# A change to a kernel

A Trainium2 kernel in Tile. Each change is traced through the code before it is run; then its result is given, and at the end why.

## The inputs

From the reference program:

~~~python
D_MODEL = 1024
BATCH = 1
SEQ = 256
DEPTH = 1
HEAD_DIM = 64
N_HEADS_A = 8
N_KV_A = 2
GQA_GROUP = N_HEADS_A // N_KV_A
N_HEADS_B = 8
WIDTH_A = N_HEADS_A * HEAD_DIM
WIDTH_B = N_HEADS_B * HEAD_DIM
KV_WIDTH_A = N_KV_A * HEAD_DIM
IN_WIDTH = WIDTH_A + 2 * KV_WIDTH_A + 3 * WIDTH_B
D_FF = 2816
CONV_WIDTH = 3
GRID_W = 64
ROPE_THETA = 10000.0
ROPE_AXIS_DIM = HEAD_DIM // 2
Q_BLOCK = 128
DIL_BLOCK = 64
DILATED_PATTERNS = ((128, 1), (512, 4), (2048, 16))
NORM_EPS = 1e-6
NEG_INF = -1e30
DEPTH_2 = 2
CTX_LEN = 256
ATT_HEADS = 8
ATT_HEAD_DIM = 64
ATT_QK_DIM = ATT_HEADS * 2 * ATT_HEAD_DIM
ATT_V_DIM = ATT_HEADS * 2 * ATT_HEAD_DIM
ROPE_BASE = 10000.0
ROPE_PAIRS = ATT_HEAD_DIM // 4
SSD_D_INNER = 2 * D_MODEL
SSD_HEAD_DIM = 64
SSD_HEADS = SSD_D_INNER // SSD_HEAD_DIM
SSD_GROUPS = 8
SSD_STATE = 128
SSD_CONV = 5
SSD_CHUNK = 128
SSD_CONV_DIM = SSD_D_INNER + 2 * SSD_GROUPS * SSD_STATE
D_FF_2 = 4 * D_MODEL
N_BRANCH = 2
N_MOD = 6
_drawn_inputs = setup_inputs
def setup_inputs(seed=0):
    out = dict(first_inputs(seed))
    for name, value in second_inputs(seed + 1).items():
        if name != "x":
            out[name + "_2"] = value
    return out
def setup_inputs(seed=0):
    import zlib
    import numpy as np
    out = dict(_drawn_inputs(seed))
    spreads = {}
    factors = {'conv_b': 4.52,
     'norm_mix_g_2': 4.553,
     'conv_b_2': 8.0,
     'ssd_d_2': 8.0,
     'ssd_norm_g_2': 7.683,
     'lambda_q1_2': 4.79,
     'lambda_k1_2': 8.0,
     'lambda_q2_2': 8.0,
     'lambda_k2_2': 8.0,
     'attn_subln_g_2': 8.0}
    for name, (base, spread) in spreads.items():
        noise = np.random.default_rng([zlib.crc32(name.encode()), seed]).standard_normal(out[name].shape)
        drawn = base * np.exp(spread * noise) if base else spread * noise
        out[name] = __import__('jax').numpy.asarray(drawn.astype(out[name].dtype))
    for name, factor in factors.items():
        out[name] = (out[name] * factor).astype(out[name].dtype)
    return out
~~~

## The kernel

This version passes the check below. Parts that the changes do not touch are left out, as marked.

~~~python
import math
from contextlib import ExitStack
from itertools import islice
import numpy as np
import concourse.bacc as bacc
import concourse.bass as bass
import concourse.tile as tile
from concourse import mybir
from concourse.bass_utils import run_bass_kernel_spmd
F32 = mybir.dt.float32
F32R = mybir.dt.float32r
I32 = mybir.dt.int32
# ... lines 13 to 18 left out
P = 128
SEGS = (slice(256, 512), slice(0, 256))
EPS = 1e-6
ADD, SUB, MUL, MIN, MAX = ALU.add, ALU.subtract, ALU.mult, ALU.min, ALU.max
# ... lines 23 to 45 left out
def bmid(ap, n):
    p, w = ap.shape
    return ap.rearrange("p (o w) -> p o w", o=1).broadcast_to([p, n, w])
def blast(ap, n):
    p, w = ap.shape
# ... lines 51 to 56 stand in the diff
    ([("ga", 0), ("ga", 1), ("ga", 2), ("ga", 3), ("gs", 0)],
     [[("ao", 0)], [("ao", 1)], [("ao", 2)], [("ao", 3)], [("gs", 1)], [], [("gs", 2)], [("gs", 3)]]),
)
class Stream:
    def __init__(self, gen, carry=False):
        self.gen, self.credit, self.carry = gen, 0, carry
    def run(self, columns):
        self.credit = columns + (self.credit if self.carry else 0)
        while self.credit > 0:
            n = next(self.gen, None)
            if n is None:
                break
            self.credit -= n
class Build:
    def __init__(self, tc, aps, es, stop=None):
        self.tc, self.nc, self.a, self.es, self.stop = tc, tc.nc, aps, es, stop
        self.pin = False
    def pool(self, name, bufs=1, space=None, reuse=None, side=None):
        kw = {} if side is None else {"side": side}
        if space is not None:
            kw["space"] = space
        if reuse:
            kw["reuse_waits"] = reuse
        return self.tc.tile_pool(name=name, bufs=bufs, **kw)
    def wload(self, src, nk=8, cols=256):
        nc = self.nc
        raw = self.wraw.tile([P, 8, 256], F32, tag="raw", name="raw")
        nc.sync.dma_start(raw[:, :nk, :cols], src)
        w = []
        for c in range(0, cols, 128):
            hi = self.whl.tile([P, 8, 128], F32R, tag="whi", name="whi")
            lo = self.whl.tile([P, 8, 128], F32R, tag="wlo", name="wlo")
            r = raw[:, :nk, c:c + 128]
            h = hi[:, :nk, :]
            nc.scalar.copy(h, r)
            nc.vector.tensor_tensor(out=lo[:, :nk, :], in0=r, in1=h.bitcast(F32), op=SUB)
            w.append((hi, lo))
        return w
    def wloadB(self, src, pool, bufs):
        nc = self.nc
        raw = self.wraw.tile([P, 8, 256], F32, tag="raw", name="raw")
# ... lines 98 to 105 left out
    def mmA_g(self, out, w, m, x, tok, nk=8, k0=0, start=True, stop=True):
        whi, wlo = w[m]
        xhi, xlo = x
        for k in range(nk):
            a, b = whi[:, k, :], wlo[:, k, :]
            xh, xl = xhi(k0 + k, tok), xlo(k0 + k, tok)
            self.mmul(out, a, xh, start=start and k == 0, stop=False)
            self.mmul(out, a, xl, start=False, stop=False)
            self.mmul(out, b, xh, start=False, stop=stop and k == nk - 1)
            yield 3 * (tok.stop - tok.start)
# ... lines 116 to 127 left out
        for _ in self.mm2_g(*args, **kw):
            pass
    def mmA(self, *args, **kw):
        for _ in self.mmA_g(*args, **kw):
            pass
    def mmH_g(self, out, w, m, x, segs, **kw):
        for t in segs:
            yield from self.mmA_g(out[:, t], w, m, x, t, **kw)
    def mmH(self, *args, **kw):
        for _ in self.mmH_g(*args, **kw):
            pass
    def mmB_g(self, out, w, x, tok, ks=range(8), start=True):
        whi, wlo = w
# ... lines 141 to 149 left out
        for _ in self.mmB_g(*args, **kw):
# ... lines 151 to 164 left out
        for _ in range(3):
# ... lines 166 to 169 left out
    def fnorm(self, src, kts, n, dim, pool):
        nc = self.nc
        acc = pool.tile([P, n], F32, tag="sqa", name="sqa")
        for i, k in enumerate(kts):
            if i == 0:
                nc.scalar.activation(out=acc, in_=src(k), func=AF.Square)
            else:
                sq = pool.tile([P, n], F32, tag="sq", name="sq", bufs=2)
                nc.scalar.activation(out=sq, in_=src(k), func=AF.Square)
                nc.vector.tensor_tensor(out=acc, in0=acc, in1=sq, op=ADD)
        return self.rstd([acc], n, dim, pool)
    def rstd(self, accs, n, dim, pool, between=None):
        nc = self.nc
        nt = n // P
        ps = self.psC.tile([P, 512], F32, tag="C", name="psn")
        for t in range(nt):
            for i, acc in enumerate(accs):
                self.mmul(ps[:, t:t + 1], acc[:, t * P:(t + 1) * P], self.one1[:, :1], start=i == 0, stop=i == len(accs) - 1,
                          skip_group_check=True)
        v = pool.tile([P, nt], F32, tag=f"nv{nt}", name="nv")
        nc.vector.tensor_scalar(out=v, in0=ps[:, :nt], scalar1=1.0 / dim, scalar2=EPS, op0=MUL, op1=ADD)
        ti = pool.tile([P, nt], F32, tag=f"nti{nt}", name="nti")
        y = pool.tile([P, nt], F32, tag=f"nty{nt}", name="nty")
        nc.vector.tensor_scalar(out=ti.bitcast(I32), in0=v.bitcast(I32), scalar1=1, scalar2=None,
                                op0=ALU.arith_shift_right)
        nc.vector.tensor_scalar(out=y.bitcast(I32), in0=ti.bitcast(I32), scalar1=-1.0,
                                scalar2=float(0x5F3759DF), op0=MUL, op1=ADD)
        for c in (-3.0, -12.0, -768.0):
            for t in range(nt):
                o = slice(t, t + 1)
                nc.vector.tensor_scalar(out=ti[:, o], in0=y[:, o], scalar1=y[:, o], scalar2=v[:, o], op0=MUL, op1=MUL)
            for t in range(nt):
                o = slice(t, t + 1)
                nc.vector.scalar_tensor_tensor(out=y[:, o], in0=ti[:, o], scalar=c, in1=y[:, o], op0=ADD, op1=MUL)
        dg = pool.tile([P, n], F32, tag=f"ndg{nt}", name="ndg")
        pr = self.psC.tile([P, 512], F32, tag="C", name="psr")
        if between:
            between()
        for t in range(nt):
            o = slice(t * P, (t + 1) * P)
            self.last = nc.vector.tensor_scalar(out=dg[:, o], in0=self.con("ident"), scalar1=y[:, t:t + 1], scalar2=-1.0 / 8192,
                                                op0=MUL, op1=MUL).ins
            self.mmul(pr[:, o], self.one1, dg[:, o], start=True, stop=True)
        return pr[:, :n]
    def vec(self, k, i=0, n=None):
        o = VEC_O[k] + i
        return self.vecs[:, o:o + (VEC_W[k] if n is None else n)]
# ... lines 217 to 219 left out
    def con(self, k):
        o = CON_O[k]
        return self.cons[:, o:o + CON_W[k]]
    def setup(self):
        nc, a, es = self.nc, self.a, self.es
        cp = self.cp = es.enter_context(self.pool("const"))
        self.wraw = es.enter_context(self.pool("wraw", 3))
        self.hp = es.enter_context(self.pool("hp"))
        self.dr = es.enter_context(self.pool("dr", space=DRAM))
        self.mm = es.enter_context(self.pool("mm", 3, space=PSUM))
        self.psA = es.enter_context(self.pool("psA", 2, space=PSUM))
        self.psB = es.enter_context(self.pool("psB", 1, space=PSUM))
        self.psC = es.enter_context(self.pool("psC", 1, space=PSUM))
        self.psD = es.enter_context(self.pool("psD", 1, space=PSUM))
        self.cons = cp.tile([P, CON_N], F32, name="cons")
        self.vecs = cp.tile([P, VEC_N], F32, name="vecs")
        self.one1 = cp.tile([P, P], F32, name="one1")
        nc.vector.memset(self.one1, 1.0)
    def hview(self, hi, lo):
        return (lambda k, t: hi[:, k, t], lambda k, t: lo[:, k, t])
    def transpose(self, out, in_):
        n = in_.shape[0]
        i = self.nc.tensor.transpose(out, in_, self.con("ident")[:n, :n])
        if self.pin:
            self.tc.keep_in_program_order(i)
    def mmul(self, *args, **kw):
        i = self.nc.tensor.matmul(*args, **kw)
        if self.pin:
            self.tc.keep_in_program_order(i)
    def ada_start(self, wk):
        nc, a, cp = self.nc, self.a, self.cp
# ... lines 251 to 262 left out
        self.mod = [cp.tile([P, 48, 2], F32, name=f"mod{l}") for l in range(2)]
    def ada(self, l, j, pool):
        for _ in self.ada_g(l, j, pool, (self.psD, "D")):
# ... lines 266 to 269 left out
        raw = pool.tile([P, 8, 256], F32, tag="araw", name="araw", bufs=2)
# ... lines 271 to 275 left out
        ps = psum[0].tile([P, 512], F32, tag=psum[1], name="psada")
# ... lines 277 to 298 left out
    def modcoef(self, l, which, g, col):
        nc = self.nc
        t = self.cp.tile([P, 8], F32, tag=f"A{which}{col}", name="Acoef")
        nc.vector.scalar_tensor_tensor(out=t, in0=self.mod[l][:, which * 8:which * 8 + 8, col], scalar=1.0,
                                       in1=g, op0=ADD, op1=MUL)
        return t
    def block1(self, xl, xc):
        nc, a = self.nc, self.a
        S = 256
        tk = slice(0, S)
        self.pin = True
# ... lines 310 to 317 left out
            raw = self.wraw.tile([P, 8, 256], F32, tag="raw", name="raw")
# ... lines 319 to 324 left out
            pskv = self.mm.tile([P, 512], F32, tag="mm", name="pskv")
# ... lines 326 to 342 left out
                    sq = wa.tile([P, S], F32, tag="sq", name="sq", bufs=2)
# ... lines 344 to 361 left out
                gs = wa.tile([P, 2, 64], F32, name="gs" + nm)
# ... lines 363 to 370 left out
            qT = {nm: wa.tile([P, n, S], F32, name="T" + nm) for nm, n in (("qa", 4), ("qb", 4), ("kb", 4), ("ka", 2))}
# ... lines 372 to 402 left out
                ps = self.mm.tile([P, 512], F32, tag="mm", name="psqk")
# ... lines 404 to 410 left out
                pt = self.mm.tile([P, 512], F32, tag="mm", name="ptq")
# ... lines 412 to 464 left out
                ps = self.psA.tile([P, 512], F32, tag="A", name="pss")
# ... lines 466 to 485 left out
                pt = self.psB.tile([P, 512], F32, tag="B", name="ptp")
# ... lines 487 to 538 left out
                    pso[c] = self.mm.tile([P, 512], F32, tag="mm", name="psx")
# ... lines 540 to 587 left out
            self.whl = self.es.enter_context(self.pool("whl", 4, reuse="tile"))
# ... lines 589 to 605 left out
                    ps = self.mm.tile([P, 512], F32, tag="mm", name="psx")
                    for m in range(2):
                        if c == 3 and m == 1:
                            ps1 = self.mm.tile([P, 512], F32, tag="mm", name="psx")
# ... lines 610 to 630 left out
            def between():
                for _ in ad:
                    pass
# ... lines 634 to 638 left out
        with ExitStack() as es:
            wk = es.enter_context(self.pool("ffn", reuse="tile"))
# ... lines 641 to 643 left out
            hx = self.hview(hhi, hlo)
# ... lines 645 to 652 left out
            for m in range(22):
                w = self.wload(a["w_up"][m]) if m > 1 else ups[m]
                ps = self.mm.tile([P, 512], F32, tag="mm", name="psu")
# ... lines 656 to 662 left out
                for i, u in enumerate(us):
                    ci = 2 * m + i
                    y = wk.tile([P, S], F32, tag=f"cy{i}", name="cy", bufs=4)
                    nc.scalar.activation(out=y, in_=u, func=AF.Identity, scale=self.v1("cw", 44 + ci, 1),
                                         bias=self.v1("cb", ci, 1))
# ... lines 668 to 671 left out
                    ys.append(y)
# ... lines 673 to 675 left out
                if m in (4, 9, 14, 19):
                    self.ada(0, NADA + 1 + m // 5, wk)
# ... lines 678 to 683 stand in the diff
                    w = self.wload(a["w_down"][c, :, k0:k0 + nk, :], nk=nk)
                    for m in range(2):
# ... lines 686 to 694 stand in the diff
        xa = wk.tile([P, 8, n], F32, tag="araw", name="xa", bufs=2)
        r = self.fnorm(lambda k: x[:, k, :], range(8), n, 1024, wk)
        for k in range(8):
            nc.vector.tensor_scalar(out=xa[:, k, :], in0=x[:, k, :], scalar1=A[:, k:k + 1], scalar2=None, op0=MUL)
        for k in range(8):
            t, h = xa[:, k, :], hi[:, k, t0:t0 + n]
            nc.vector.tensor_tensor(out=t, in0=t, in1=r, op=MUL)
            nc.scalar.activation(out=h, in_=t, func=AF.Identity, bias=B(k))
            nc.vector.scalar_tensor_tensor(out=lo[:, k, t0:t0 + n], in0=t, scalar=B(k), in1=h.bitcast(F32), op0=ADD, op1=SUB)
# ... lines 704 to 773 stand in the diff
        att = []
        with ExitStack() as es:
            wk = es.enter_context(self.pool("att", reuse="tile"))
# ... lines 777 to 801 left out
            lat, ctx = slice(0, 256), slice(256, 512)
            def v_g(p, t2s):
# ... lines 804 to 806 left out
                for t2 in t2s:
                    ps = self.mm.tile([P, 512], F32, tag="mm", name="psv2")
                    for t in range(2):
                        tt = 2 * t2 + t
# ... lines 811 to 817 stand in the diff
                def put_k(src, t):
                    for c in range(2):
                        for o in (c, 1 - c):
                            nc.scalar.copy(khh[c][half(o), t], src[half(c)])
                        nc.vector.tensor_tensor(out=klo[half(c), t], in0=src[half(c)], in1=khh[c][half(c), t].bitcast(F32), op=SUB)
                def put_q(src, t):
                    for c in range(2):
# ... lines 825 to 832 stand in the diff
                ps = self.mm.tile([P, 512], F32, tag="mm", name="psq2")
                yield from self.mmA_g(ps[:, :NQ], w, 0, hx, slice(0, NQ))
                qr = rope(ps[:, lat])
                if not lat_only:
                    put_q(ps[:, ctx], ctx)
                put_q(qr, lat)
# ... lines 839 to 849 left out
            def scores(h, us):
# ... lines 851 to 858 left out
                for c in range(2):
                    ps = self.psA.tile([P, 512], F32, tag="A", name="pss2")
# ... lines 861 to 868 left out
                    for i, u in enumerate(us):
                        nc.scalar.activation(out=pt_[:, i * kw:(i + 1) * kw], in_=ps[:, i * kw:(i + 1) * kw], func=AF.Exp,
                                             scale=0.125, bias=mx[:, i:i + 1], accum_out=sm[:, c, u:u + 1])
# ... lines 872 to 882 left out
                pb = self.psB.tile([P, 512], F32, tag="B", name="ptp2")
# ... lines 884 to 912 left out
            def headout(h, o2):
                pb = self.psD.tile([P, 512], F32, tag="D", name="pto2")
                for u in range(nu):
                    self.transpose(pb[:, u * 128:(u + 1) * 128], o2[:, u, :])
                if not lat_only or h % 2 == 0:
                    head["o"] = (self.op.tile([P, 512], F32R, tag="op", name="ahi"), self.op.tile([P, 512], F32R, tag="op", name="alo"))
                ohi, olo = head["o"]
                o = slice((h % 2) * 256, (h % 2) * 256 + 256) if lat_only else slice(0, 512)
                ahi, alo = ohi[:, o], olo[:, o]
# ... lines 922 to 932 stand in the diff
            n, prs, pts, done = len(units), {}, {}, None
            for i in range(n + 2):
                if i < n:
                    h, us = units[i]
# ... lines 937 to 942 stand in the diff
                    done = None
                if i > 1:
# ... lines 945 to 948 left out
                bg.run(step)
                if 0 < i <= n:
                    pts[i - 1] = turn(prs.pop(i - 1))
                bg.run(step)
# ... lines 953 to 959 stand in the diff
        tq = slice(0, NQ)
        ax = (lambda k, t: att[k][0][:, t], lambda k, t: att[k][1][:, t])
        ths = []
        if saved:
            for m in range(2 * NQ // 512):
                th = wk.tile([P, 512], F32, tag="th", name="th", bufs=2)
                nc.sync.dma_start(self.cols(th, NQ), self.rows(self.t2d, c, m, NQ))
                ths.append(th)
# ... lines 968 to 973 left out
                ps = self.mm.tile([P, 512], F32, tag="mm", name="psao")
# ... lines 975 to 981 left out
    def cols(self, t, NQ):
        return t.rearrange("p (o t) -> p o t", t=NQ)
    def gate_g(self, l, g, hx, NQ, c, wk, tags, ths, dst):
        nc = self.nc
        tq = slice(0, NQ)
# ... lines 987 to 990 left out
                ps = self.mm.tile([P, 512], F32, tag="mm", name="ps" + g)
# ... lines 992 to 998 left out
    def fill_g(self, l, jobs, hx, att, NQ, wk, tags=("th", "th")):
# ... lines 1000 to 1004 left out
    def ssd(self, l, hx, NQ, att):
        nc, a = self.nc, self.a
        lat_only = NQ == 256
        tq = slice(0, NQ)
# ... lines 1009 to 1011 left out
        with ExitStack() as es:
# ... lines 1013 to 1034 left out
                ps = self.mm.tile([P, 512], F32, tag="mm", name="psB")
                yield from self.mmA_g(ps, w, 0, hx, slice(0, 512))
                conv(ps, 512, 16 + g, BT)
                ps = self.mm.tile([P, 512], F32, tag="mm", name="psC")
# ... lines 1039 to 1044 left out
                    ps = self.mm.tile([P, 512], F32, tag="mm", name="psxs")
# ... lines 1046 to 1054 left out
                        ps = self.mm.tile([P, 512], F32, tag="mm", name="psz")
# ... lines 1056 to 1062 left out
            for _ in front_g(0):
                pass
            def products(g, us):
                if g < 7:
                    yield from front_g(g + 1)
                yield from z_g(g, us)
                yield from self.fill_g(l, PLAN[l][1][g], hx, att, NQ, wk)
                if g == 7:
# ... lines 1071 to 1077 stand in the diff
                bg = Stream(products(g, us))
                total = 48 * NQ + (24 * (1536 + NQ) if g < 7 else 0) + 48 * NQ * sum(2 if j == "o" else 1 for j, _ in PLAN[l][1][g])
                if g == 7:
# ... lines 1081 to 1083 left out
                bg.run(step)
                pb = self.psB.tile([P, 512], F32, tag="B", name="ptB")
# ... lines 1086 to 1101 left out
                    pb = self.psB.tile([P, 512], F32, tag="B", name="ptx")
# ... lines 1103 to 1120 left out
                        ps = self.psD.tile([P, 512], F32, tag="D", name="psst")
# ... lines 1122 to 1161 left out
                        py_[0] = self.psA.tile([P, 512], F32, tag="A", name="psy").rearrange("p (j t) -> p j t", j=2)
# ... lines 1163 to 1245 left out
            self.pso = [self.mm.tile([P, 512], F32, tag="mm", name="psso") for _ in range(NQ // 256)]
        outs = [self.pso[m * NQ // 512][:, m * NQ % 512:m * NQ % 512 + NQ] for m in range(2)]
        yx = (lambda k, t: ys[k][0][:, t], lambda k, t: ys[k][1][:, t])
        yield from self.mm2_g(outs, w, yx, slice(0, NQ), k0=8 * kh, start=i == 0, stop=i == 1)
# ... lines 1250 to 1254 left out
    def merge_mlp(self, l, hx, ys, NQ, xsrc, es_x, es_op):
        nc, a = self.nc, self.a
        last = l == 1
        tq = slice(0, NQ)
        cols = range(NQ // 256)
        lat, ctx = slice(0, 256), slice(256, 512)
        xp = es_x.enter_context(self.pool(f"x{l + 1}", reuse="tile", side="right"))
        ea = ExitStack()
        ar = ea.enter_context(self.pool("ar", reuse="tile", side="right"))
# ... lines 1264 to 1272 stand in the diff
                for kt in range(8):
                    t = wk.tile([P, 512], F32, tag="yr", name="yr", bufs=3)
                    nc.sync.dma_start(t, self.yd[kt])
# ... lines 1276 to 1278 left out
            xs = []
            for c in range(4):
                th = thg[:, 2 * c:2 * c + 2, :]
                t2 = [wk.tile([P, 512], F32, tag="t2", name="t2", bufs=3) for _ in range(NQ // 256)]
# ... lines 1283 to 1310 left out
            for k in range(8):
                mh = self.op.tile([P, 512], F32R, tag="op", name="mh")
                ml = self.op.tile([P, 512], F32R, tag="op", name="ml")
                self.split(mh[:, tq], ml[:, tq], thg[:, k, :])
                ms.append((mh, ml))
            mx = (lambda k, t: ms[k][0][:, t], lambda k, t: ms[k][1][:, t])
            m2 = self.cp.tile([P, 8, 2], F32, tag="m2", name="m2")
            nc.vector.tensor_scalar(out=m2, in0=self.mod[l][:, 16:24, :], scalar1=0.5, scalar2=None, op0=MUL)
            h = self.new_h()
            A = [self.modcoef(l, 4, self.vec(f"nmlp{l}"), col) for col in cols]
            B = lambda col, k, n=1: self.mod[l][:, 24 + k:24 + k + n, col]
# ... lines 1322 to 1327 stand in the diff
                t = slice(256 * col, 256 * col + 256)
                ps = self.mm.tile([P, 512], F32, tag="mm", name="pso")
                yield from self.mm2_g([ps[:, :256], ps[:, 256:]], w2[c], mx, t)
                x2 = xs[col][:, 2 * c:2 * c + 2, :]
                for m in range(2):
# ... lines 1333 to 1369 stand in the diff
                nc.vector.tensor_tensor(out=h[1][:, :, 256:258], in0=blast(B(0, 0, 8), 2), in1=h[0][:, :, 256:258].bitcast(F32), op=SUB)
                for c in range(4):
                    run(o2_g(c, 0))
            else:
                for job in ((0, 1), (0, 0), (1, 1), (1, 0), (2, 1), (3, 1)):
# ... lines 1375 to 1383 stand in the diff
            wk = es.enter_context(self.pool("mlp", reuse="tile"))
            hx = self.hview(*h)
            hid = {}
# ... lines 1387 to 1391 left out
            def up1(c, t, w):
                ps = self.mm.tile([P, 512], F32, tag="mm", name="psm1")
                self.mm2([ps[:, :256], ps[:, 256:]], w, hx, t)
                u = wk.tile([P, 512], F32, tag="rl", name="rl", bufs=2)
                nc.scalar.activation(out=u, in_=ps, func=AF.Relu)
                nc.vector.tensor_tensor(out=u, in0=u, in1=u, op=MUL)
                for m in range(2):
                    hidden(2 * c + m, t, u[:, m * 256:m * 256 + 256])
            def lift(c, m, ps):
                u = wk.tile([P, 256], F32, tag="rl", name="rl", bufs=2)
# ... lines 1402 to 1411 left out
                        ps = self.mm.tile([P, 512], F32, tag="mm", name="psm1")
# ... lines 1413 to 1417 left out
                            u = wk.tile([P, NQ], F32, tag="rl", name="rl", bufs=2)
# ... lines 1419 to 1424 left out
            def down(q, toks):
                for c in range(4):
                    w = self.wload(a["w_m2"][l, c, q])
                    for m in range(2):
                        k = 2 * c + m
                        ps = self.mm.tile([P, 512], F32, tag="mm", name="psm2")
                        self.mmA(ps[:, toks], w, m, dx, toks, k0=8 * q)
                        for col in cols:
                            t = slice(col * 256, (col + 1) * 256)
                            if t.start >= toks.start and t.stop <= toks.stop:
# ... lines 1435 to 1447 stand in the diff
                    for m in range(2):
                        lift(c, m, pss[c][m])
# ... lines 1450 to 1457 stand in the diff
                run(ad)
            self.pin = False
            up(range(2, 4))
# ... lines 1461 to 1481 stand in the diff
            d = self.dr.tile([P, 8, 256], F32, tag=f"xd{l}{col}", name=f"xd{l}{col}")
# ... lines 1483 to 1494 stand in the diff
        nc, a = self.nc, self.a
        self.setup()
        ex = ExitStack()
        xp = ex.enter_context(self.pool("x0", side="right"))
        xl = xp.tile([P, 8, 256], F32, name="xl")
# ... lines 1500 to 1523 stand in the diff
    row = lambda v: np.broadcast_to(np.asarray(v, np.float32).reshape(1, -1), (P, np.asarray(v).size))
    out = np.zeros((P, VEC_N), np.float32)
# ... lines 1526 to 1564 left out
    ar = (tok // 64).astype(np.float32)[:, None] * inv
    ac = (tok % 64).astype(np.float32)[:, None] * inv
# ... lines 1567 to 1589 left out
def wtile(w, cols=256):
# ... lines 1591 to 1599 left out
    cols = np.concatenate([64 * np.arange(10)[:, None] + ROPE1, np.arange(640, 2304).reshape(-1, 64)])
# ... lines 1601 to 1609 left out
    q, k, v, z, xs, B, C, dt, ga, gs = (w[:, :, a:b] for a, b in (
        (0, 1024), (1024, 2048), (2048, 3072), (3072, 5120), (5120, 7168), (7168, 8192), (8192, 9216),
        (9216, 9280), (9280, 10304), (10304, 11328)))
    pair = lambda x, y: np.stack([x.reshape(1024, 8, 128), y.reshape(1024, 8, 128)], 2).reshape(1024, 2048)
    d["w_qk"] = L(lambda l: wtile(pair(q[l], k[l])))
# ... lines 1615 to 1618 left out
    d["w_dt"] = L(lambda l: wtile(np.concatenate([dt[l], np.zeros((1024, 64), np.float32)], 1), 128)[0])
# ... lines 1620 to 1639 left out
~~~

## The check

Each version is built for the chip and then run in the instruction-level simulator with its race detector on. The run must end, and the outputs must be finite and agree with the reference within bounds. A version can fail by a data race, a semaphore race, a deadlock, NaN or inf, wrong values, a read of memory that it has not written, or a refusal by the build. The simulator fills memory that was never written with NaN and refuses most reads of bytes that still belong to an earlier tile. Tile gives a tile its slot at its first write; tiles of one tag take their slots in the order in which the code first writes them, while other ready work may be reordered; a deadlock over slots is found when the kernel is built. The race detector takes semaphore waits and drains, with what follows from them, as order. Queue order serves between TensorE's matmuls and transposes, except in the row-tile case below; on another engine it does not order a compute instruction's write after an earlier compute instruction's read, whatever the distance. It also counts as data races, when nothing orders them, two engines on one PSUM bank and 32-partition quadrant, reads included; two matmuls from different row tiles of one tiling mode into one bank and quadrant; and two Pool instructions in which different Q7 cores both read or both write the same 16 partitions, the cores being counted from each operand's start partition. A wait on an engine's compute instruction covers its earlier compute instructions. Most reads of SBUF or PSUM bytes last written under another tensor's name are refused, padding included.

## Change 1, to the kernel above

~~~diff
--- before.py
+++ after.py
@@ -51,6 +51,7 @@
     return ap.rearrange("p (w o) -> p w o", o=1).broadcast_to([p, w, n])
 ROPE1 = np.arange(64).reshape(2, 2, 16).transpose(1, 0, 2).reshape(-1)
 B1_STEP = [7] * 12 + [3.2] * 6
+DT_STEP = (1, 4, 5, 6)
 NADA = 4
 PLAN = (
     ([("gs", 0), ("gs", 1), ("gs", 2)], [[("o", 0)], [("o", 1)], [("o", 2)], [("o", 3)], [], [], [], [("gs", 3)]]),
@@ -678,6 +679,8 @@
             gx = self.hview(ghi, glo)
             h0 = self.new_h()
             self.mix_h(0, xc, 1, wk, h0)
+            accs, A = [], self.modcoef(0, 1, self.vec("nmix0"), 0)
+            xa = wk.tile([P, 8, 256], F32, tag="araw", name="xa", bufs=2)
             for c in range(4):
                 ps = [self.mm.tile([P, 512], F32, tag="mm", name=f"psd{m}") for m in range(2)]
                 for k0, nk in ((0, 8), (8, 8), (16, 6)):
@@ -686,9 +689,11 @@
                         self.mmA(ps[m][:, :S], w, m, gx, tk, nk=nk, k0=k0, start=k0 == 0, stop=k0 == 16)
                 for m in range(2):
                     nc.vector.tensor_tensor(out=xl[:, 2 * c + m, :], in0=ps[m][:, :S], in1=xl[:, 2 * c + m, :], op=ADD)
+                self.settle(xl[:, 2 * c:2 * c + 2, :], c, accs, lambda c: wk.tile([P, 512], F32, tag=f"sq{c % 3}", name="sqx"), xa, A)
                 if c < 3:
                     self.ada(0, NADA + 5 + c, wk)
-        return h0
+            first = self.lead(0, h0, accs, xa)
+        return h0, first
     def modulated(self, wk, x, t0, A, B, hi, lo):
         nc = self.nc
         n = 256
@@ -704,70 +709,112 @@
     def mix_h(self, l, x, col, wk, h):
         A = self.modcoef(l, 1, self.vec(f"nmix{l}"), col)
         self.modulated(wk, x, 256 * col, A, lambda k: self.mod[l][:, k, col:col + 1], *h)
+    def settle(self, x2, c, accs, tile, xa=None, A=None):
+        nc = self.nc
+        sq = tile(c).rearrange("p (m t) -> p m t", m=2)
+        nc.scalar.activation(out=sq, in_=x2, func=AF.Square)
+        if c in (1, 2):
+            nc.vector.tensor_tensor(out=accs[0], in0=accs[0], in1=sq, op=ADD)
+        else:
+            accs.append(sq)
+        for m in range(2 if xa is not None else 0):
+            k = 2 * c + m
+            nc.vector.tensor_scalar(out=xa[:, k, :], in0=x2[:, m], scalar1=A[:, k:k + 1], scalar2=None, op0=MUL)
+    def norm(self, accs, between=None):
+        return self.rstd([s[:, m] for s in accs for m in range(2)], 256, 1024, self.cp, between)
+    def apply(self, xa, r, B, h, t0):
+        nc = self.nc
+        for k in range(8):
+            t, o = xa[:, k, :], slice(t0, t0 + 256)
+            hh = h[0][:, k, o]
+            nc.vector.tensor_tensor(out=t, in0=t, in1=r, op=MUL)
+            nc.scalar.activation(out=hh, in_=t, func=AF.Identity, bias=B(k))
+            nc.vector.scalar_tensor_tensor(out=h[1][:, k, o], in0=t, scalar=B(k), in1=hh.bitcast(F32), op0=ADD, op1=SUB)
+    def run_g(self, g, n=99):
+        for _ in islice(g, n):
+            pass
+    def lead(self, l, h, accs, xa):
+        self.pin = True
+        hx = self.hview(*h)
+        lat, ctx = SEGS[1], SEGS[0]
+        wd = self.wload(self.a["w_dt"][l], cols=128)
+        wq = self.wload(self.a["w_qk"][l, 0])
+        pd = self.mm.tile([P, 512], F32, tag="mm", name="psdt")
+        pk = self.mm.tile([P, 512], F32, tag="mm", name="psk2")
+        part = lambda t: (self.mmA_g(pd[:, t], wd, 0, hx, t), self.mmA_g(pk[:, t], wq, 1, hx, t))
+        gd, gk = part(ctx)
+        def between():
+            self.run_g(gd)
+            self.run_g(gk, 5)
+        r = self.norm(accs, between)
+        self.apply(xa, r, lambda k: self.mod[l][:, k, 0:1], h, 0)
+        self.run_g(gk)
+        for _ in zip(*part(lat)):
+            pass
+        return pd, pk, wq
     def new_h(self):
         return (self.hp.tile([P, 8, 512], F32R, tag="hhi", name="hhi"), self.hp.tile([P, 8, 512], F32R, tag="hlo", name="hlo"))
-    def dt_part(self, l, hx, lat_only):
-        nc, a = self.nc, self.a
-        with ExitStack() as es:
-            wk = es.enter_context(self.pool("dtw", reuse="tile"))
-            w = self.wload(a["w_dt"][l], cols=128)
-            ps = self.mm.tile([P, 512], F32, tag="mm", name="psdt")
-            self.mmH(ps, w, 0, hx, SEGS)
-            T = lambda n: wk.tile([64, 512], F32, name=n)
-            v, e, w1, q, dtT = T("dv"), T("de"), T("dw"), T("dq"), T("dtT")
-            nc.scalar.activation(out=v, in_=ps[:64], func=AF.Identity, bias=self.vec(f"dtb{l}")[:64])
-            nc.vector.scalar_tensor_tensor(out=e, in0=v, scalar=-1.0, in1=v, op0=MUL, op1=MAX)
-            nc.scalar.activation(out=e, in_=e, func=AF.Exp, scale=-1.0)
-            nc.vector.tensor_scalar(out=w1, in0=e, scalar1=2.0, scalar2=None, op0=ADD)
-            nc.vector.reciprocal(out=w1, in_=w1)
-            nc.vector.tensor_tensor(out=e, in0=e, in1=w1, op=MUL)
-            nc.vector.tensor_tensor(out=w1, in0=e, in1=e, op=MUL)
-            nc.vector.tensor_scalar(out=q, in0=w1, scalar1=1.0 / 19, scalar2=None, op0=MUL)
-            for j in (17, 15, 13, 11, 9, 7, 5, 3):
-                nc.vector.scalar_tensor_tensor(out=q, in0=q, scalar=1.0 / j, in1=w1, op0=ADD, op1=MUL)
-            nc.vector.scalar_tensor_tensor(out=q, in0=q, scalar=1.0, in1=e, op0=ADD, op1=MUL)
-            nc.vector.tensor_scalar(out=v, in0=v, scalar1=0.0, scalar2=None, op0=MAX)
-            nc.vector.scalar_tensor_tensor(out=dtT, in0=q, scalar=2.0, in1=v, op0=MUL, op1=ADD)
-            an = wk.tile([64, 1], F32, name="an")
-            nc.scalar.activation(out=an, in_=self.vec(f"alog{l}")[:64], func=AF.Exp)
-            nc.vector.tensor_scalar(out=an, in0=an, scalar1=-1.0, scalar2=None, op0=MUL)
-            daT = e
-            nc.vector.tensor_scalar(out=daT, in0=dtT, scalar1=an, scalar2=None, op0=MUL)
-            cp = self.cp
-            R4 = lambda n: cp.tile([P, 4, 64], F32, tag=n, name=n)
-            self.dt_tok, self.dk, self.dec, self.cs_tok = R4("dttok"), R4("dk"), R4("dec"), R4("cstok")
-            da_tok = wk.tile([P, 4, 64], F32, name="datok")
-            pt = self.psB.tile([P, 512], F32, tag="B", name="ptdt")
-            for c in range(4):
-                self.transpose(pt[:, c * 64:(c + 1) * 64], dtT[:, c * 128:(c + 1) * 128])
-            for c in range(4):
-                self.transpose(pt[:, 256 + c * 64:256 + (c + 1) * 64], daT[:, c * 128:(c + 1) * 128])
-            nc.vector.tensor_copy(self.dt_tok, pt[:, :256].rearrange("p (c h) -> p c h", c=4))
-            nc.vector.tensor_copy(da_tok, pt[:, 256:].rearrange("p (c h) -> p c h", c=4))
-            pc = self.psD.tile([P, 512], F32, tag="D", name="pscs")
-            for c in range(4):
-                for d, m in enumerate(("mf", "mb")):
-                    self.mmul(pc[32 * d:32 * d + 32, c * 128:(c + 1) * 128], da_tok[:, c, 32 * d:32 * d + 32],
-                                     self.con(m), start=True, stop=True, skip_group_check=True)
-            csT = wk.tile([64, 4, 128], F32, name="csT")
-            nc.vector.tensor_copy(csT, pc[:64].rearrange("p (c l) -> p c l", c=4))
-            self.csd = self.dr.tile([4, 64, 128], F32, tag=f"csd{l}", name=f"csd{l}")
-            nc.sync.dma_start(self.csd.rearrange("c h l -> h c l"), csT)
-            pt = self.psB.tile([P, 512], F32, tag="B", name="ptcs")
-            for c in range(4):
-                self.transpose(pt[:, c * 64:(c + 1) * 64], csT[:, c, :])
-            nc.vector.tensor_copy(self.cs_tok, pt[:, :256].rearrange("p (c h) -> p c h", c=4))
-            pd = self.psD.tile([P, 512], F32, tag="D", name="psdec")
-            self.mmul(pd[:, :256], self.one1, da_tok.rearrange("p c h -> p (c h)"), start=True, stop=True)
-            p3 = pd[:, :256].rearrange("p (c h) -> p c h", c=4)
-            nc.scalar.activation(out=self.dec, in_=p3, func=AF.Exp)
-            nc.vector.tensor_tensor(out=self.dk, in0=p3, in1=self.cs_tok, op=SUB)
-            nc.scalar.activation(out=self.dk, in_=self.dk, func=AF.Exp)
-            nc.vector.tensor_tensor(out=self.dk, in0=self.dk, in1=self.dt_tok, op=MUL)
-            if lat_only:
-                for c, o, h in ((2, 3, slice(0, 32)), (3, 2, slice(32, 64))):
-                    nc.vector.tensor_tensor(out=self.dk[:, c, h], in0=self.dk[:, c, h], in1=self.dec[:, o, h], op=MUL)
-    def attention(self, l, hx, NQ):
+    def dt_g(self, l, ps, lat_only):
+        nc = self.nc
+        T = lambda n: self.op.tile([P, 512], F32R, tag="op", name=n).bitcast(F32)[:64]
+        v, e, w1, q, dtT = T("dv"), T("de"), T("dw"), T("dq"), T("dtT")
+        nc.scalar.activation(out=v, in_=ps[:64], func=AF.Identity, bias=self.vec(f"dtb{l}")[:64])
+        yield
+        nc.vector.scalar_tensor_tensor(out=e, in0=v, scalar=-1.0, in1=v, op0=MUL, op1=MAX)
+        nc.scalar.activation(out=e, in_=e, func=AF.Exp, scale=-1.0)
+        nc.vector.tensor_scalar(out=w1, in0=e, scalar1=2.0, scalar2=None, op0=ADD)
+        nc.vector.reciprocal(out=w1, in_=w1)
+        nc.vector.tensor_tensor(out=e, in0=e, in1=w1, op=MUL)
+        nc.vector.tensor_tensor(out=w1, in0=e, in1=e, op=MUL)
+        nc.vector.tensor_scalar(out=q, in0=w1, scalar1=1.0 / 19, scalar2=None, op0=MUL)
+        for j in (17, 15, 13, 11, 9, 7, 5, 3):
+            nc.vector.scalar_tensor_tensor(out=q, in0=q, scalar=1.0 / j, in1=w1, op0=ADD, op1=MUL)
+        nc.vector.scalar_tensor_tensor(out=q, in0=q, scalar=1.0, in1=e, op0=ADD, op1=MUL)
+        nc.vector.tensor_scalar(out=v, in0=v, scalar1=0.0, scalar2=None, op0=MAX)
+        nc.vector.scalar_tensor_tensor(out=dtT, in0=q, scalar=2.0, in1=v, op0=MUL, op1=ADD)
+        an = self.cp.tile([64, 1], F32, tag="an", name="an")
+        nc.scalar.activation(out=an, in_=self.vec(f"alog{l}")[:64], func=AF.Exp)
+        nc.vector.tensor_scalar(out=an, in0=an, scalar1=-1.0, scalar2=None, op0=MUL)
+        daT = e
+        nc.vector.tensor_scalar(out=daT, in0=dtT, scalar1=an, scalar2=None, op0=MUL)
+        cp = self.cp
+        R4 = lambda n: cp.tile([P, 4, 64], F32, tag=n, name=n)
+        self.dt_tok, self.dk, self.dec, self.cs_tok = R4("dttok"), R4("dk"), R4("dec"), R4("cstok")
+        da_tok = self.op.tile([P, 512], F32R, tag="op", name="datok").bitcast(F32)[:, :256].rearrange("p (c h) -> p c h", c=4)
+        yield
+        pt = self.psB.tile([P, 512], F32, tag="B", name="ptdt")
+        for c in range(4):
+            self.transpose(pt[:, c * 64:(c + 1) * 64], dtT[:, c * 128:(c + 1) * 128])
+        for c in range(4):
+            self.transpose(pt[:, 256 + c * 64:256 + (c + 1) * 64], daT[:, c * 128:(c + 1) * 128])
+        nc.vector.tensor_copy(self.dt_tok, pt[:, :256].rearrange("p (c h) -> p c h", c=4))
+        nc.vector.tensor_copy(da_tok, pt[:, 256:].rearrange("p (c h) -> p c h", c=4))
+        yield
+        pc = self.psD.tile([P, 512], F32, tag="D", name="pscs")
+        for c in range(4):
+            for d, m in enumerate(("mf", "mb")):
+                self.mmul(pc[32 * d:32 * d + 32, c * 128:(c + 1) * 128], da_tok[:, c, 32 * d:32 * d + 32],
+                                 self.con(m), start=True, stop=True, skip_group_check=True)
+        csT = T("csT").rearrange("p (c l) -> p c l", c=4)
+        nc.vector.tensor_copy(csT, pc[:64].rearrange("p (c l) -> p c l", c=4))
+        self.csd = self.dr.tile([4, 64, 128], F32, tag=f"csd{l}", name=f"csd{l}")
+        nc.sync.dma_start(self.csd.rearrange("c h l -> h c l"), csT)
+        yield
+        pt = self.psB.tile([P, 512], F32, tag="B", name="ptcs")
+        for c in range(4):
+            self.transpose(pt[:, c * 64:(c + 1) * 64], csT[:, c, :])
+        nc.vector.tensor_copy(self.cs_tok, pt[:, :256].rearrange("p (c h) -> p c h", c=4))
+        pd = self.psD.tile([P, 512], F32, tag="D", name="psdec")
+        self.mmul(pd[:, :256], self.one1, da_tok.rearrange("p c h -> p (c h)"), start=True, stop=True)
+        p3 = pd[:, :256].rearrange("p (c h) -> p c h", c=4)
+        nc.scalar.activation(out=self.dec, in_=p3, func=AF.Exp)
+        nc.vector.tensor_tensor(out=self.dk, in0=p3, in1=self.cs_tok, op=SUB)
+        nc.scalar.activation(out=self.dk, in_=self.dk, func=AF.Exp)
+        nc.vector.tensor_tensor(out=self.dk, in0=self.dk, in1=self.dt_tok, op=MUL)
+        if lat_only:
+            for c, o, h in ((2, 3, slice(0, 32)), (3, 2, slice(32, 64))):
+                nc.vector.tensor_tensor(out=self.dk[:, c, h], in0=self.dk[:, c, h], in1=self.dec[:, o, h], op=MUL)
+    def attention(self, l, hx, NQ, psd, psk, wq):
         nc, a = self.nc, self.a
         lat_only = NQ == 256
         lam_init = 0.8 - 0.6 * math.exp(-0.3 * l)
@@ -811,7 +858,7 @@
                         yield from self.mmB_g(ps[:, t * 256:(t + 1) * 256], w, hx, slice(tt * 128, (tt + 1) * 128))
                     nc.scalar.copy(V[:, 2 * t2:2 * t2 + 2, :], ps.rearrange("p (a b) -> p a b", a=2))
             def qk_g(h):
-                w = self.wload(a["w_qk"][l, h])
+                w = self.wload(a["w_qk"][l, h]) if h else wq
                 khh = [wk.tile([P, 512], F32R, tag=f"khh{c}", name="khh", bufs=2) for c in range(2)]
                 klo = wk.tile([P, 512], F32R, tag="klo", name="klo", bufs=2)
                 qhl = [wk.tile([P, NQ], F32R, tag=f"qhl{c}", name="qhl", bufs=2) for c in range(2)]
@@ -825,8 +872,11 @@
                         nc.scalar.copy(qhl[c][half(c), t], src[half(c)])
                         nc.vector.tensor_tensor(out=qhl[c][half(1 - c), t], in0=src[half(c)],
                                                 in1=qhl[c][half(c), t].bitcast(F32), op=SUB)
-                ps = self.mm.tile([P, 512], F32, tag="mm", name="psk2")
-                yield from self.mmH_g(ps, w, 1, hx, SEGS if h == 0 else (slice(0, 512),))
+                if h:
+                    ps = self.mm.tile([P, 512], F32, tag="mm", name="psk2")
+                    yield from self.mmA_g(ps, w, 1, hx, slice(0, 512))
+                else:
+                    ps = psk
                 kr = rope(ps[:, lat])
                 put_k(ps[:, ctx], ctx)
                 put_k(kr, lat)
@@ -922,11 +972,12 @@
                 nc.scalar.activation(out=ahi, in_=pb[:, :NQ], func=AF.Identity, scale=gsub)
                 nc.vector.scalar_tensor_tensor(out=alo, in0=pb[:, :NQ], scalar=gsub, in1=ahi.bitcast(F32), op0=MUL, op1=SUB)
                 att.append((ahi, alo))
+            dt = self.dt_g(l, psd, lat_only)
+            next(dt)
             for _ in qk_g(0):
                 pass
             for _ in v_g(0, (1, 0)):
                 pass
-            self.pin = True
             bg = Stream(products())
             step = (24 * 512 * 2 + 24 * NQ) / (3 * len(groups))
             units = [(h, us) for h in range(8) for us in groups]
@@ -937,6 +988,8 @@
                     while h not in qk:
                         bg.run(256)
                     prs[i] = scores(h, us)
+                if i in DT_STEP:
+                    next(dt, None)
                 bg.run(step)
                 if done is not None:
                     headout(*done)
@@ -953,7 +1006,6 @@
             bg.run(2 * step)
             headout(*done)
             bg.run(1e9)
-            self.pin = False
         return att
     def att_out_g(self, l, hx, att, NQ, c, wk, saved):
         nc, a = self.nc, self.a
@@ -1071,7 +1123,6 @@
                     self.so = self.so_g(l, ys, NQ, 0, 0)
                     for _ in range(6):
                         yield next(self.so)
-            self.pin = True
             nch = 2 if lat_only else 4
             for g in range(8):
                 us = []
@@ -1264,9 +1315,7 @@
         with ExitStack() as es:
             wk = es.enter_context(self.pool("mg", reuse="tile"))
             thg = wk.tile([P, 8, NQ], F32, name="thg")
-            def run(g, n=99):
-                for _ in islice(g, n):
-                    pass
+            run = self.run_g
             if self.yd is not None:
                 yh = self.hp.tile([P, 8, 512], F32R, tag="hhi", name="yh")
                 yl = self.hp.tile([P, 8, 512], F32R, tag="hlo", name="yl")
@@ -1322,6 +1371,12 @@
             w2 = {}
             accs = {col: [] for col in cols}
             xa = [None if last else ar.tile([P, 8, 256], F32, tag="araw", name="xa", bufs=2) for _ in cols]
+            def sqt(c, col):
+                if c == 0:
+                    return (wk if col else ar).tile([P, 512], F32, tag="yr" if col else "sqf", name="sqf", bufs=3 if col else 1)
+                if c < 3 or col:
+                    return wk.tile([P, 512], F32, tag="t2", name="sqt", bufs=3)
+                return ar.tile([P, 512], F32, tag="sql", name="sql")
             def o2_g(c, col):
                 if c not in w2:
                     w2[c] = self.wload(a["w_o2"][l, c])
@@ -1333,37 +1388,13 @@
                     k = 2 * c + m
                     nc.vector.scalar_tensor_tensor(out=x2[:, m], in0=ps[:, m * 256:m * 256 + 256], scalar=m2[:, k, col:col + 1],
                                                    in1=x2[:, m], op0=MUL, op1=ADD)
-                ac = accs[col]
-                if c == 0:
-                    sq = (wk if col else ar).tile([P, 512], F32, tag="yr" if col else "sqf", name="sqf", bufs=3 if col else 1)
-                elif c < 3 or col:
-                    sq = wk.tile([P, 512], F32, tag="t2", name="sqt", bufs=3)
-                else:
-                    sq = ar.tile([P, 512], F32, tag="sql", name="sql")
-                sq = sq.rearrange("p (m t) -> p m t", m=2)
-                nc.scalar.activation(out=sq, in_=x2, func=AF.Square)
-                if c in (1, 2):
-                    nc.vector.tensor_tensor(out=ac[0], in0=ac[0], in1=sq, op=ADD)
-                else:
-                    ac.append(sq)
-                for m in range(2):
+                self.settle(x2, c, accs[col], lambda c: sqt(c, col), xa[col], A[col])
+                for m in range(2 if last else 0):
                     k = 2 * c + m
-                    if last:
-                        hh = h[0][:, k, :256]
-                        nc.scalar.activation(out=hh, in_=x2[:, m], func=AF.Identity, scale=A[0][:, k:k + 1])
-                        nc.vector.scalar_tensor_tensor(out=h[1][:, k, :256], in0=x2[:, m], scalar=A[0][:, k:k + 1],
-                                                       in1=hh.bitcast(F32), op0=MUL, op1=SUB)
-                    else:
-                        nc.vector.tensor_scalar(out=xa[col][:, k, :], in0=x2[:, m], scalar1=A[col][:, k:k + 1], scalar2=None, op0=MUL)
-            def norm(col, between):
-                return self.rstd([s[:, m] for s in accs[col] for m in range(2)], 256, 1024, self.cp, between)
-            def apply(col, r):
-                for k in range(8):
-                    t, o = xa[col][:, k, :], slice(256 * col, 256 * col + 256)
-                    hh = h[0][:, k, o]
-                    nc.vector.tensor_tensor(out=t, in0=t, in1=r, op=MUL)
-                    nc.scalar.activation(out=hh, in_=t, func=AF.Identity, bias=B(col, k))
-                    nc.vector.scalar_tensor_tensor(out=h[1][:, k, o], in0=t, scalar=B(col, k), in1=hh.bitcast(F32), op0=ADD, op1=SUB)
+                    hh = h[0][:, k, :256]
+                    nc.scalar.activation(out=hh, in_=x2[:, m], func=AF.Identity, scale=A[0][:, k:k + 1])
+                    nc.vector.scalar_tensor_tensor(out=h[1][:, k, :256], in0=x2[:, m], scalar=A[0][:, k:k + 1],
+                                                   in1=hh.bitcast(F32), op0=MUL, op1=SUB)
             w1 = []
             if last:
                 nc.vector.tensor_copy(h[0][:, :, 256:258], blast(B(0, 0, 8), 2))
@@ -1375,9 +1406,9 @@
                     run(o2_g(*job))
                 g = o2_g(2, 0)
                 run(g, 4)
-                r = norm(1, lambda: run(g))
+                r = self.norm(accs[1], lambda: run(g))
                 w1 = [self.wload(a["w_m1"][l, 0])]
-                apply(1, r)
+                self.apply(xa[1], r, lambda k: B(1, k), h, 256)
                 run(o2_g(3, 0))
         es_op.close()
         with ExitStack() as es:
@@ -1435,13 +1466,21 @@
                                 nc.vector.scalar_tensor_tensor(
                                     out=xs[col][:, k, :], in0=ps[:, t], scalar=self.mod[l][:, 40 + k, col:col + 1],
                                     in1=xs[col][:, k, :], op0=MUL, op1=ADD)
+                    if q == 3 and toks.start == 0:
+                        self.settle(xs[0][:, 2 * c:2 * c + 2, :], c, sums, sq3, xo, Ao)
+            def sq3(c):
+                if c in (0, 3):
+                    return ar.tile([P, 512], F32, tag="sqf" if c == 0 else "sql", name="sq3")
+                return wk.tile([P, 512], F32, tag="rl", name="sq3", bufs=2)
+            sums = []
+            Ao = self.vec("fin") if last else self.modcoef(1, 1, self.vec("nmix1"), 0)
             w1 += [self.wload(a["w_m1"][l, c]) for c in range(len(w1), 2)]
             if last:
                 pss = [[self.mm.tile([P, 512], F32, tag="mm", name="psm1") for m in range(2)],
                        [self.psA.tile([P, 512], F32, tag="A", name="psm1") for m in range(2)]]
                 gs = [self.mm2_g([p[:, :258] for p in pss[c]], w1[c], hx, slice(0, 258)) for c in range(2)]
                 run(gs[0])
-                r = norm(0, lambda: run(gs[1]))
+                r = self.norm(accs[0], lambda: run(gs[1]))
                 rs = wk.tile([P, 256], F32, name="rs")
                 nc.scalar.copy(rs, r)
                 for c in range(2):
@@ -1450,8 +1489,8 @@
             else:
                 up1(0, ctx, w1[0])
                 ad = self.ada_g(1, 0, ar, (self.psD, "D"), raws=[self.ada_load1(1, 0, ar)])
-                r = norm(0, lambda: up1(1, ctx, w1[1]))
-                apply(0, r)
+                r = self.norm(accs[0], lambda: up1(1, ctx, w1[1]))
+                self.apply(xa[0], r, lambda k: B(0, k), h, 0)
                 run(ad, 2)
                 up1(0, lat, w1[0])
                 up1(1, lat, w1[1])
@@ -1461,21 +1500,26 @@
             for q in range(1, 4):
                 up(range(4 * q, 4 * q + 4))
                 down(q - 1, tq)
+            if not last:
+                down(3, ctx)
+                h = self.new_h()
+                self.mix_h(1, xs[1], 1, ar, h)
+            xo = ar.tile([P, 8, 256], F32, tag="araw", name="xo", bufs=1 if last else 2)
+            down(3, lat)
             if last:
-                down(3, tq)
-                ea.close()
-                return xs, None
-            down(3, ctx)
-            h = self.new_h()
-            self.mix_h(1, xs[1], 1, ar, h)
-            down(3, lat)
+                r = self.norm(sums)
+                for q in range(4):
+                    o = xo[:, 2 * q:2 * q + 2, :]
+                    nc.vector.tensor_tensor(out=o, in0=o, in1=bmid(r, 2), op=MUL)
+                    nc.sync.dma_start(a["out"][:, 2 * q:2 * q + 2, :], o)
+                first = None
+            else:
+                first = self.lead(1, h, sums, xo)
             ea.close()
-        return xs, h
-    def layer(self, l, xs, h, es_x, es_new):
+        return xs, h, first
+    def layer(self, l, xs, h, first, es_x, es_new):
         nc = self.nc
         NQ = 512 if l == 0 else 256
-        with ExitStack() as es:
-            self.mix_h(l, xs[0], 0, es.enter_context(self.pool("ph", reuse="tile")), h)
         hx = self.hview(*h)
         xsrc = []
         for col in range(NQ // 256):
@@ -1483,12 +1527,11 @@
             nc.sync.dma_start(d, xs[col])
             xsrc.append(d)
         es_x.close()
-        self.dt_part(l, hx, NQ == 256)
         eo = ExitStack()
         self.op = eo.enter_context(self.pool("op", 16, reuse="tile"))
         self.t2d = self.dr.tile([8, P, NQ], F32, tag=f"t2d{l}", name=f"t2d{l}")
         self.gsd = self.dr.tile([8, P, NQ], F32, tag=f"gsd{l}", name=f"gsd{l}")
-        att = self.attention(l, hx, NQ)
+        att = self.attention(l, hx, NQ, *first)
         ys = self.ssd(l, hx, NQ, att)
         return self.merge_mlp(l, hx, ys, NQ, xsrc, es_new, eo)
     def run(self):
@@ -1500,24 +1543,16 @@
         self.vb1 = xp.tile([P, B1_N], F32, name="vb1")
         nc.scalar.dma_start(self.vb1, a["vb1"])
         xc = xp.tile([P, 8, 256], F32, name="xc")
-        h = self.block1(xl, xc)
+        h, first = self.block1(xl, xc)
         ex1 = ExitStack()
-        xs, h = self.layer(0, [xl, xc], h, ex, ex1)
+        xs, h, first = self.layer(0, [xl, xc], h, first, ex, ex1)
         if self.stop == "l0":
             nc.sync.dma_start(a["out"], xs[0])
             nc.sync.dma_start(a["outc"], xs[1])
             ex1.close()
             return
         ex2 = ExitStack()
-        xs, _ = self.layer(1, xs, h, ex1, ex2)
-        with ExitStack() as es:
-            wk = es.enter_context(self.pool("fin", reuse="tile"))
-            r = self.fnorm(lambda k: xs[0][:, k, :], range(8), 256, 1024, wk)
-            o = wk.tile([P, 8, 256], F32, name="o")
-            for k in range(8):
-                nc.vector.scalar_tensor_tensor(out=o[:, k, :], in0=xs[0][:, k, :], scalar=self.vec("fin", k, 1), in1=r,
-                                               op0=MUL, op1=MUL)
-                nc.sync.dma_start(a["out"][:, k, :], o[:, k, :])
+        self.layer(1, xs, h, first, ex1, ex2)
         ex2.close()
 def pack_vecs(i):
     t = lambda v: np.asarray(v, np.float32).reshape(-1, P).T
~~~

### Trace

1. The hunks in diff order.
   - `DT_STEP` is a constant.
   - The end of block1 gains `accs`, a coefficient tile `A`, `xa` (pool ffn, tag `araw`, `bufs=2`), a `settle` per `c` with scratch tag `f"sq{c % 3}"`, and `lead` before the ffn pool closes.
   - New methods are `settle`, `norm`, `apply`, `run_g` and `lead`. `lead` takes two `mm` PSUM slots, `wraw`/`whl` slots and psC.
   - `dt_part` becomes the generator `dt_g`, with scratch in the 16-slot `op` pool, psB and psD.
   - `attention` receives `psd, psk, wq`. `qk_g(0)` reads `psk`.
   - The pin toggles in attention and ssd go away.
   - `merge_mlp` uses `settle`, moves the final norm into itself, and adds `sq3` (tags `sqf`, `sql`, `rl`) and `xo` (tag `araw`).
   - `layer` and `run` pass `first` along.

2. Scratch tags in block1. The call is `lambda c: wk.tile([P, 512], F32, tag=f"sq{c % 3}", name="sqx")`. For c = 0, 1, 2, 3 the tags are `sq0`, `sq1`, `sq2`, `sq0`. The pool is `self.pool("ffn", reuse="tile")`, whose default is `bufs=1`, and the call passes no `bufs`. So the tile of c = 3 needs the one slot that the tile of c = 0 took.

3. How long does the c = 0 tile live? In `settle`, c = 0 goes to the `else` arm, so `accs = [S0]`. At c = 1 the arm is `accs[0] = accs[0] + sq`, so S0 is written again and S1 is done. At c = 2 the same holds with S2. At c = 3 the code runs `sq = tile(c)...`, then `nc.scalar.activation(out=sq, ...)`, then `accs.append(sq)`, giving `accs = [S0, S3]`. S0 is not finished at that point: it carries the sum of the squares of k-tiles 0 to 5, and it is read later by `norm`.

4. The reads. `norm` passes `[s[:, m] for s in accs for m in range(2)]`, that is S0[:,0], S0[:,1], S3[:,0], S3[:,1], with n = 256, so `nt = 2`. The loop in `rstd` has `t` outside and the accumulators inside. The TensorE order is:
   - t=0: S0m0, S0m1, S3m0, S3m1
   - t=1: S0m0, S0m1, S3m0, S3m1

   All go through `self.mmul`. With `self.pin` True (set in block1 and again in `lead`), each is kept in program order.

5. Can the slot be handed over? S3's first write is the Square activation of c = 3. It needs the `sq0` slot, which is free only once every accessor of S0 is done. Those accessors include the t=1 matmuls on S0m0 and S0m1. They stand behind the t=0 matmuls on S3m0 and S3m1 in the pinned order, and those need the activation that writes S3. The cycle is: S3 write → release of S0 → matmul t=1 on S0 → matmul t=0 on S3 → S3 write.

6. Could another arrangement break the cycle? Might the scheduler hoist the t=1 reads of S0? `keep_in_program_order(i)` forbids that. Might a second slot exist? The fnorm tags are `sq` and `sqa`, which are other names, and nothing printed gives `sq0` more than one buffer. Might S3 be an in-place reuse of S0? It is a fresh `tile()` call, so it is a separate tile with its own slot need. The slot deadlock stands and belongs to the build's scheduling.

7. `araw` in ffn: xa takes one of two slots at c = 0 and holds it until `apply`. `self.ada(0, NADA + 5 + c, wk)` cycles its `araw` through the other slot, each released within its own call as far as the printed lines show. `mix_h`'s xa precedes them and finishes without needing later tiles. No cycle there.

8. `mm` slots in `lead`: `pd` and `pk` hold two of three. Between `lead` and attention no other `mm` tile is requested. In attention, `next(dt)` reads `psd` in `v = Identity(ps[:64] + bias)` before the first yield, which frees that slot. `psk` is read in `rope` and `put_k` right before the q matmul chain. The third slot serves `psq2` in the meantime, so the three suffice.

9. Weights in `lead`: `wd` takes one hi/lo pair and `wq` two, three of the four `whl` slots per tag. `wq` stays until `qk_g(0)`, where `w = ... if h else wq` uses entry 0. The next loads can take the free slots.

10. `between` in `lead` runs ctx matmuls from `h` columns 256:512, written by `mix_h(0, xc, 1, ...)` in block1 and by `mix_h(1, xs[1], 1, ar, h)` in `merge_mlp`. The lat matmuls come after `apply` at t0 = 0. Each `start` covers its own columns, and the groups in one bank open one after another: ctx is complete in `run_g(gd)` and `run_g(gk)` before `zip(*part(lat))`. A cleared written-bit on finished ctx data does no harm, since `first_mm` clears bits and not data, as the Trainium skill's PSUM page states.

11. `dt_g` in `op`: v, e, w1, q, dtT, datok and csT are seven of 16 slots. The four `next` calls at i = 1, 4, 5, 6 finish the generator, since after the priming call three yields remain and the fourth call ends it. The reads of `dtT` and `e` are in the psB step, so their slots return well before heads fill the pool. `.bitcast(F32)[:64]` starts at partition 0, which suits the 64-row activation.

12. `merge_mlp` scratch: in `sq3`, c = 0 uses `sqf` and c = 3 uses `sql`, which are distinct, so both live accumulators have their own slots. c = 1 and 2 take `rl` with two buffers. The earlier `sqf`/`sql` tiles were last read by `self.norm(accs[0], ...)`, before `down(3, lat)`. `sums` and `Ao` are set before the first `down`, and `xo` before `down(3, lat)`. The condition `toks.start == 0` excludes the ctx call. This shows the block1 tags differ from the pattern that works.

13. Weighing: the only fault found is the `sq0` collision of steps 2 to 6. It does not depend on timing, and it arises in block1, ahead of every later place. The forecast is that scheduling the build will find no slot for the c = 3 square tile and will report a deadlock.

Verdict before the run: it deadlocks (chance of passing: 4 in 100).

### Result

The version deadlocked.

~~~text
DeadlockException: Deadlock detected!
Tile an_16123 (needed by I-16124, InstActivation from kernel.py::776) is waiting for a slot of tag 'an' (without tag= or offset=, a tile's tag is its name) of pool 'const' (bufs=1); all of that tag's slots are held by an_4888.
Tile sqx_4380 (needed by I-4381, InstActivation from kernel.py::715) is waiting for a slot of tag 'sq0' of pool 'ffn' (bufs=1); all of that tag's slots are held by sqx_3778.
Tile whi_4792 (needed by I-4794, InstTensorCopy from kernel.py::92) is waiting for a slot of tag 'whi' (without tag= or offset=, a tile's tag is its name) of pool 'whl' (bufs=4); all of that tag's slots are held by whi_4386, whi_4392, whi_4396, whi_4788.
Tile raw_5038 (needed by I-5039, InstDMACopy from kernel.py::85) is waiting for a slot of tag 'raw' (without tag= or offset=, a tile's tag is its name) of pool 'wraw' (bufs=3); all of that tag's slots are held by raw_4656, raw_4786, raw_4943.
If the tiles on a line above must be live at the same time, raise bufs= for their tag or give some of them another tag.
  line 1669, in kernel: with tile.TileContext(nc) as tc:
~~~

## Trying a fix

Step 5 found it: sqx_4380, the square of c = 3, waits for tag sq0 of pool ffn, bufs=1, held by sqx_3778, that of c = 0. The repair can give the two accumulators separate slots; the squares of c = 1 and 2 can share one.

~~~diff
--- before.py
+++ after.py
@@ -690,5 +690,5 @@
                 for m in range(2):
                     nc.vector.tensor_tensor(out=xl[:, 2 * c + m, :], in0=ps[m][:, :S], in1=xl[:, 2 * c + m, :], op=ADD)
-                self.settle(xl[:, 2 * c:2 * c + 2, :], c, accs, lambda c: wk.tile([P, 512], F32, tag=f"sq{c % 3}", name="sqx"), xa, A)
+                self.settle(xl[:, 2 * c:2 * c + 2, :], c, accs, lambda c: wk.tile([P, 512], F32, tag=f"sq{(c + 1) // 2}", name="sqx"), xa, A)
                 if c < 3:
                     self.ada(0, NADA + 5 + c, wk)
~~~

The tags become sq0, sq1, sq1, sq2, so both accumulators stay live. The tile of c = 2 waits only for the addition of c = 1, which needs nothing later. Three tags of the same size remain, so the pool's space does not grow. The waits on an, whi and raw look like consequences of the blocked pinned order. The main risk is a hidden fault in the moved dt work or the final norm. Chance of passing: 83 in 100.

The patched version read memory that it had not written, or went out of bounds.

~~~text
RuntimeError: Attempt to read data for sbuf tensor mod1_301 (id: 64) accessed memory that's uninitialized
~~~

### A second try, on top of the first

The build now gets past scheduling, so the slot deadlock is gone and a fault that it hid shows: `mod1_301` is read before it is written. `Ao` stands before the `last` branches, and for layer 0 it calls `self.modcoef(1, 1, ...)`, which reads eight columns of `self.mod[1]`. The first printed layer-1 job, `self.ada_g(1, 0, ...)`, comes later; the rest likely run in left-out lines of `up`. Tile orders a read only after writes earlier in the code. The change set this off by hoisting the coefficient; formerly it was formed after `down(3, lat)`. The repair must form `Ao` after the writes of the eight columns that it reads, yet before `settle` uses it. Beside `xo` both hold: `mix_h(1, xs[1], ...)` just above already reads the same `which` range, and only `down(3, lat)` uses `Ao`.

~~~diff
--- before.py
+++ after.py
@@ -1474,5 +1474,4 @@
                 return wk.tile([P, 512], F32, tag="rl", name="sq3", bufs=2)
             sums = []
-            Ao = self.vec("fin") if last else self.modcoef(1, 1, self.vec("nmix1"), 0)
             w1 += [self.wload(a["w_m1"][l, c]) for c in range(len(w1), 2)]
             if last:
@@ -1505,4 +1504,5 @@
                 h = self.new_h()
                 self.mix_h(1, xs[1], 1, ar, h)
+            Ao = self.vec("fin") if last else self.modcoef(1, 1, self.vec("nmix1"), 0)
             xo = ar.tile([P, 8, 256], F32, tag="araw", name="xo", bufs=1 if last else 2)
             down(3, lat)
~~~

The coefficient is now read where `mix_h` for the context half already reads the same columns in the kernel that passed, so they are written by then. The closure in `down` finds `Ao` set, since its guard asks for `q == 3` and a start of 0. No tile is added, and the `A10` tile of layer 0 has finished long before. A further fault in the moved `dt_g`, `lead` or final norm could still be hidden, as the simulator stopped early. Chance of passing: 86 in 100.

The patched version passed the check.

The run confirms both moves together: the three scratch tags let the build schedule, and `Ao` beside `xo` is formed from written bytes; the patched version was not run on a chip. It cures both faults. It gives up only the early forming of `Ao`, and no other place needs mending.

In the second forecast, "already reads the same columns" is false for the last index: `mix_h` above takes 1, `Ao` takes 0. The writers in `up` were a guess, since those lines are left out; that index 0 is written by then rests on the run.

## Why change 1 failed

The rule that decides the deadlock is that a tile takes its slot at its first write and that tiles sharing a tag queue for its slots. It comes from the check's text and the message. Before the change `fnorm` summed every square into one `sqa` tile, so no second accumulator had to live beside the first.

The second fault has another rule: a read is ordered only after the writes that stand before it in the code, so a value read earlier must still come after its writer. The simulator's message shows the breach as a read of memory never written. `layer` used to form this coefficient after `merge_mlp` had returned, and that version passed, so its source was written by then.

On a chip. The build stops while the instructions are being ordered, so no program exists and nothing reaches a chip.

The trace in hindsight. The forecast was right, by the true cause: steps 2 to 5 decided it, and the message confirms the slot count and the pair of tiles. In step 10, "Each `start` covers its own columns" holds for the data written but not for the bits: the PSUM page has it clear those of the whole 2 KiB bank on the written quadrants. The step's next sentence allows for that.

Step 12 noted that `Ao` is "set before the first `down`" without asking who had written its source. That was a second fault: the run after the first patch stopped on it, and the patched version, with `Ao` after `mix_h(1, xs[1], 1, ar, h)`, passes. So step 13's single fault was one of two. Step 7 rests partly on left-out lines of `ada_g`.

To carry over. When scratch tiles get a computed tag, list the tags per trip and check that no tile's last access has to wait for a later tile that needs its slot. When a coefficient is computed earlier, find who writes its source and keep the read after that write in the code.
